# A change to a kernel

A Trainium2 kernel in raw Bass. Each change is traced through the code before it is run; then its result is given, and at the end why.

## The inputs

From the reference program:

~~~python
D_MODEL = 1024
BATCH = 1
SEQ = 1024
DEPTH = 2
POOL_WINDOWS = (2, 4, 8, 16)
POOL_GROUPS = len(POOL_WINDOWS)
POOL_WIDTH = D_MODEL // 2
POOL_GROUP_DIM = POOL_WIDTH // POOL_GROUPS
DIFF_HEADS = 4
DIFF_WIDTH = D_MODEL - POOL_WIDTH
DIFF_VDIM = DIFF_WIDTH // DIFF_HEADS
DIFF_QKDIM = DIFF_VDIM // 2
AB_IN = POOL_WIDTH + 3 * DIFF_WIDTH
Q_BLOCK = 128
ROPE_THETA = 10000.0
MLSTM_HEADS = 4
MLSTM_V_WIDTH = D_MODEL
MLSTM_VDIM = MLSTM_V_WIDTH // MLSTM_HEADS
MLSTM_QKDIM = MLSTM_VDIM // 2
MLSTM_QK_WIDTH = MLSTM_HEADS * MLSTM_QKDIM
MLSTM_IN = 2 * MLSTM_QK_WIDTH + 2 * MLSTM_V_WIDTH + 2 * MLSTM_HEADS
MLSTM_CONV = 4
MLSTM_CHUNK = 64
D_FF = 2816
FFN_CONV = 3
N_EVEN = (DEPTH + 1) // 2
N_ODD = DEPTH // 2
RMS_EPS = 1e-6
NEG_INF = -1e30
kernel_name = 'hybrid_pool_diffattn_mlstm_convffn'
~~~

The reference program's inputs, by name, type and shape:

~~~text
x: float32 [1, 1024, 1024]
positions: int32 [1, 1024]
ab_norm_g: float32 [1, 1024]
ab_w_in: float32 [1, 1024, 2048]
pool_w: float32 [1, 4, 128, 128]
pool_scale: float32 [1, 512]
q_norm_g: float32 [1, 64]
k_norm_g: float32 [1, 64]
lambda_q1: float32 [1, 64]
lambda_k1: float32 [1, 64]
lambda_q2: float32 [1, 64]
lambda_k2: float32 [1, 64]
subln_g: float32 [1, 128]
ab_w_out: float32 [1, 1024, 1024]
ml_norm_g: float32 [1, 1024]
ml_w_in: float32 [1, 1024, 3080]
ml_conv_w: float32 [1, 4, 1024]
ml_conv_b: float32 [1, 1024]
ml_gate_b: float32 [1, 8]
ml_out_norm_g: float32 [1, 1024]
ml_w_out: float32 [1, 1024, 1024]
ffn_norm_g: float32 [2, 1024]
ffn_w_up: float32 [2, 1024, 5632]
ffn_conv_w: float32 [2, 3, 5632]
ffn_conv_b: float32 [2, 5632]
ffn_w_down: float32 [2, 2816, 1024]
~~~

## The kernel

This version passes the check below. Parts that the changes do not touch are left out, as marked.

~~~python
import math
from contextlib import ExitStack
import concourse.bass as bass
from concourse import mybir
import numpy as np
F32 = mybir.dt.float32
F32R = mybir.dt.float32r
I32 = mybir.dt.int32
ALU = mybir.AluOpType
ACT = mybir.ActivationFunctionType
AX = mybir.AxisListType.X
P = 128
D = 1024
S = 1024
KC = D // P
TB = S // P
HALF = 512
SQ = S // 4
FIRST = 3 * P
HEADS = 4
# ... lines 21 to 24 left out
FC = DFF // P
N_PROD = 7
DOWN_ORDER = (FC - 2, 0, 1, 2, 3, FC - 1)
DOWN_SIZES = (4, 2)
LAST = len(DOWN_SIZES) - 1
PAIR0 = 4
# ... lines 31 to 38 stand in the diff
EPS = 1e-6
NEG = -1e30
LAM_INIT = 0.8 - 0.6 * math.exp(-0.3 * 0)
ROPE_THETA = 10000.0
QSCALE = QKD ** -0.5
MSCALE = P ** -0.5
# ... lines 45 to 72 left out
def program(nc, x_in, pos_in, wall, pool_w, params, lam4, consts, scratch, gated_rows, out):
    with ExitStack() as ctx:
# ... lines 75 to 125 left out
        on = at("o_normed", [P, TB, P], F32, r_res + 4 * K4)
# ... lines 127 to 218 left out
        def half(*key):
# ... lines 220 to 327 left out
        def act_stat(act, ph):
# ... lines 329 to 333 left out
            act.activation(sqt[:, :].rearrange("p (i a) -> p i a", i=TB), src, ACT.Copy).then_inc(stat_act[ph], 1)
            act.wait_ge(stat_pe[ph], 2)
            act.activation(rbc[:, :], dn[:, 0, :], ACT.Copy).then_inc(stat_act[ph], 1)
        def act_stat_factors(act, ph):
# ... lines 338 to 342 left out
            act.activation(sqt[:, :].rearrange("p (i a) -> p i a", i=TB), src, ACT.Copy).then_inc(stat_act[ph], 1)
        def act_stat_rows(act, ph):
            act.wait_ge(stat_pe[ph], 2)
            act.activation(rbc[:, :], dn[:, 0, :], ACT.Copy).then_inc(stat_act[ph], 1)
# ... lines 347 to 352 left out
        def act_norm_high(act, ph, c, X, src, ready, value):
            act.wait_ge(ready, value)
            act.activation(X[0][:, c, :], src, ACT.Copy, scale=pc(PC_NORM + ph * KC + c)).then_inc(xt_hi[ph], 1)
# ... lines 356 to 365 left out
        def dve_norm(dve, ph, c, X, src):
            dve.wait_ge(xt_hi[ph], c + 1)
            dve.scalar_tensor_tensor(X[1][:, c, :], src, pc(PC_NORM + ph * KC + c), X[0][:, c, :].bitcast(F32),
                                     ALU.mult, ALU.subtract).then_inc(xt_lo[ph], 1)
# ... lines 370 to 456 left out
        def act_copy_stat(act, g, m):
# ... lines 458 to 461 left out
            act.activation(std[:, 16 * m:16 * m + 16], sums, ACT.Copy).then_inc(xt_free, 1)
# ... lines 463 to 472 left out
        def act_wide(act, g):
# ... lines 474 to 479 left out
            act.activation(wide_rows(g)[:, :].rearrange("p (i a) -> p i a", i=16), src, ACT.Copy).then_inc(wide, 1)
# ... lines 481 to 526 left out
        def sp_tables(sp):
# ... lines 528 to 531 left out
            for t, table in ((1, cosT), (0, sinT)):
                packed = scratch[t, :, 0:SQ].rearrange("(s f) j -> f s j", s=4)
                for a in range(4):
                    to = table[32 * a:32 * a + 32, :].rearrange("f (s j) -> f s j", s=4)
                    sp.dma_start(to, packed).then_inc(tab_in, 16)
# ... lines 537 to 645 left out
        def act_OT_half(act, h, t):
            key = ("OT", h, t)
            xt_filled(act, key)
            act.activation(cat0[:, POOL_G + h, t * HALF:(t + 1) * HALF], xt, ACT.Copy, scale=sub8[:, 0:1]).then_inc(xt_free, 1)
# ... lines 650 to 657 left out
        def act_OT_last(act):
            act.wait_ge(ot_pe, 1)
            act.activation(cat0[:, POOL_G + HEADS - 1, :], pj[:, 0, :], ACT.Copy, scale=sub8[:, 0:1]).then_inc(pj_free[0], 1)
        def pool_group(t):
            return POOL_G - 1 - t
        def pe_PW(pe, t):
# ... lines 664 to 667 left out
            for half in range(2):
                o = half_take(pe, ("PW", t, half))
                pe.matmul(o, pwt[:, g * P:(g + 1) * P], prr[:, half * HALF:(half + 1) * HALF], start=True, stop=True).then_inc(pw_done, 1)
        def act_PW(act, t, halves=(0, 1)):
            g = pool_group(t)
            for half in halves:
                act.wait_ge(pw_done, 2 * t + half + 1)
                half_done(act.activation(cat0[:, g, half * HALF:(half + 1) * HALF], bank(("PW", t, half)), ACT.Copy,
                                         scale=pc(PC_POOL + g)), ("PW", t, half))
        def dve_pool(dve, t, part):
# ... lines 678 to 709 left out
            dve.tensor_tensor(prr[:, 0:w - 1], src[:, PAD:PAD + w - 1], pu[:, PAD:PAD + w - 1], ALU.subtract).then_inc(pool_r, 1)
# ... lines 711 to 798 left out
        def act_copyT(act, h, i, g):
# ... lines 800 to 808 left out
            act.activation(wT[:, idx % 2, 0:width], xt[:, 0:width], ACT.Copy).then_inc(xt_free, 1)
        def act_PV(act, h, i):
# ... lines 811 to 816 left out
            act.activation(osb[:, i, :], po, ACT.Copy, scale=rinv[:, r:r + 1]).then_inc(o_copy, 1)
# ... lines 818 to 838 left out
        def act_first_cut(act, n):
            act.wait_ge(first_in[n], 16)
            act.activation(whi[:, n, 0:FIRST], raw[:, n, 0:FIRST], ACT.Copy).then_inc(first_high, 1)
        def dve_first_cut(dve, n):
            dve.wait_ge(first_high, n + 1)
            dve.tensor_tensor(wlo[:, n, 0:FIRST], raw[:, n, 0:FIRST], whi[:, n, 0:FIRST].bitcast(F32),
                              ALU.subtract).then_inc(first_ready, 1)
        def act_rest_cut(act, n, at0=FIRST):
            act.wait_ge(w_in[n], 16)
            act.activation(whi[:, n, at0:D], raw[:, n, at0:D], ACT.Copy).then_inc(w_high, 1)
        def dve_rest_cut(dve, n, at0=FIRST):
            dve.wait_ge(w_high, td(n + 1))
            dve.tensor_tensor(wlo[:, n, at0:D], raw[:, n, at0:D], whi[:, n, at0:D].bitcast(F32),
                              ALU.subtract).then_inc(w_ready, 1)
        def act_mixer0(act):
# ... lines 854 to 866 left out
            def angles():
                act.wait_ge(s_pos, 16)
                act.activation(ang[:, :], posi[:, 0:SQ], ACT.Copy, scale=posi[:, SQ:SQ + 1].bitcast(F32)).then_inc(turn_in, 1)
                act.wait_ge(turn_in, 1)
                act.activation(turni[:, :], ang[:, :], ACT.Copy, scale=1.0 / (2 * math.pi)).then_inc(turn_in, 1)
# ... lines 872 to 1153 left out
        def act_cat(act, l, c, X, src):
            act.activation(X[0][:, c, :], src, ACT.Copy).then_inc(cat_hi[l], 1)
        def dve_cat(dve, l, q, c, X, src):
            dve.wait_ge(cat_hi[l], q + 1)
            dve.tensor_tensor(X[1][:, c, :], src, X[0][:, c, :].bitcast(F32), ALU.subtract).then_inc(cat_lo[l], 1)
# ... lines 1159 to 1183 left out
        def act_out_chunk(act, f, c):
# ... lines 1185 to 1189 left out
            if c % 2 == 0:
                evacuated(act, j)
                act.activation(f.X[0][:, c, 0:HALF], res[:, c, 0:HALF], ACT.Copy, scale=gain(f, c)).then_inc(xt_hi[ph], 1)
                act.wait_ge(t1_made, f.l * KC // 2 + c // 2 + 1)
                act.activation(f.X[0][:, c, HALF:S], f.t1[c // 2], ACT.Copy, scale=gain(f, c)).then_inc(xt_hi[ph], 1)
# ... lines 1195 to 1197 left out
        def act_pair_base(act, f, p):
            if p:
                act.wait_ge(tt_made, f.l * SUMS + 3 * p - 1)
            evacuated(act, jobs[f"out{f.l}", 2 * p])
            act.activation(rbc[:, :], res[:, 2 * p, :], ACT.Copy, scale=gain(f, 2 * p)).then_inc(t_base, 1)
        def act_pair_high(act, f, p):
            act.wait_ge(tt_made, f.l * SUMS + 3 * p + 3)
# ... lines 1205 to 1233 left out
        def dve_out_low(dve, f, c):
            ph = 2 * f.l + 1
            evacuated(dve, jobs[f"out{f.l}", c])
            if c % 2 == 0:
                dve.tensor_tensor(f.t1[c // 2], res[:, c, HALF:S], res[:, c, 0:HALF], ALU.subtract).then_inc(t1_made, 1)
                for half, x in enumerate((res[:, c, 0:HALF], f.t1[c // 2])):
                    dve.wait_ge(t1_made, f.l * KC // 2 + c // 2 + 1)
                    dve.wait_ge(xt_hi[ph], 3 * (c // 2) + half + 1)
                    at0 = half * HALF
                    dve.scalar_tensor_tensor(f.X[1][:, c, at0:at0 + HALF], x, gain(f, c), f.X[0][:, c, at0:at0 + HALF].bitcast(F32),
                                             ALU.mult, ALU.subtract).then_inc(xt_lo[ph], 1)
            else:
# ... lines 1246 to 1249 left out
                dve.scalar_tensor_tensor(f.X[1][:, c, :], res[:, c, :], gain(f, c), f.X[0][:, c, :].bitcast(F32),
                                         ALU.mult, ALU.subtract).then_inc(xt_lo[ph], 1)
        def dve_pair_sums(dve, f, p):
# ... lines 1253 to 1260 left out
            dve.scalar_tensor_tensor(t3, res[:, c, HALF:S], gain(f, c), rbc[:, HALF:S],
                                     ALU.mult, ALU.subtract).then_inc(tt_made, 1)
            dve.wait_ge(tt_made, f.l * SUMS + 3 * p + 1)
            dve.tensor_tensor(t2, t3, rbc[:, 0:HALF], ALU.add).then_inc(tt_made, 1)
            dve.wait_ge(tt_made, f.l * SUMS + 3 * p + 2)
            dve.scalar_tensor_tensor(t4, res[:, c, 0:HALF], gain(f, c), t2,
                                     ALU.mult, ALU.subtract).then_inc(tt_made, 1)
        def dve_pair_low(dve, f, p):
            dve.wait_ge(tt_hi, f.l * KC // 2 + p + 1)
            for at0, src in f.whole[p]:
                to = slice(at0, at0 + src.shape[1])
                ins = dve.tensor_tensor(f.tl[:, p, to], src, f.th[:, p, to].bitcast(F32), ALU.subtract)
# ... lines 1273 to 1290 left out
        t1_made, t_base, tt_made, tt_hi, tt_lo = (sem(x) for x in ("t1_made", "t_base", "tt_made", "tt_hi", "tt_lo"))
        c_high, c_ready, s_made, prod_done = (sem(x) for x in ("c_high", "c_ready", "s_made", "prod_done"))
        p1_copied, parts = sem("p1_copied"), sem("parts")
        center, taps, silu_done, gated = (sem(x) for x in ("center", "taps", "silu_done", "gated"))
        act_hi, act_lo = sem("act_hi"), sem("act_lo")
        a_out, dn_full, down_added = (sem(x) for x in ("a_out", "dn_full", "down_added"))
        STAGES = 4
        a_in = [sem(f"a_in{i}") for i in range(STAGES)]
        SH = 8
        STAGED = [p for p in range(len(DOWN_ORDER)) if DOWN_ORDER[p] < FC - 2]
        FIRST_PRODS = ("a11", "s1", "a12", "s4", "s2", "s3", "a22")
        PRODS = ("a11", "s2", "s3", "s1", "a22", "a12", "s4")
# ... lines 1303 to 1311 left out
        ALL_PARTS = len(FIRST_PARTS) + len(PARTS) * (FC - 1)
        def block_parts(m):
            shared = ("v22", "v21", "v12") if m >= N_BLOCK - 2 else ()
            return ("u1",) * (m >= 2) + ("u2",) + shared + ("e22", "c22", "e21", "a11", "c12")
        def block_part(m, name):
# ... lines 1317 to 1327 stand in the diff
            def __init__(self, l):
                self.l = l
                self.X = (XB, XA)[l]
                self.T0 = (T_FFN0, T_FFN1)[l]
                self.T1 = self.T0 + 2 * FC
# ... lines 1333 to 1348 left out
                self.ab = at(f"ffn_gated{l}", [P, 2, S], F32, r_m1)
                self.a = [self.ab[:, i, :] for i in range(2)]
                hi, lo = (at(f"act_{x}_buf{l}", [P, 4, S], F32R, far + o * K4) for x, o in (("hi", 0), ("lo", 8)))
                late = [at(f"act_last{l}_{i}", [P, S], F32R, r)[:, :] for i, r in enumerate((far + 14 * K4, far + 15 * K4, near + 7 * K4, near + 15 * K4))]
                self.hi = [hi[:, i, :] for i in range(4)] + late[0:4:2]
                self.lo = [lo[:, i, :] for i in range(4)] + late[1:4:2]
                self.stage = at(f"act_stage{l}", [P, 2 * STAGES, S], F32, near)
                self.pair_stage = [at(f"pair_stage{l}_{i}", [P, 7 * HALF], F32, r) for i, r in enumerate((near, far + 4 * K4))]
# ... lines 1357 to 1360 left out
                self.pair = [(halves[2 * i], halves[2 * i + 1]) for i in range(4)]
                self.u = [at(f"down_u{l}_{i}", [P, 2, HALF], F32, r) for i, r in enumerate((r_rbc, r_m1))]
# ... lines 1363 to 1372 left out
            def g_tile(self, j):
                return self.T0 + 2 * j + (j == 0) + DOWN_SIZES[0] * (j >= FC)
            def u_tile(self, j):
                return self.T0 + 2 * j + (j != 0) + DOWN_SIZES[0] * (j >= FC)
# ... lines 1377 to 1412 left out
        def act_cut(act, f, t):
# ... lines 1414 to 1416 left out
            if t < 2 * W_RING:
                act.wait_ge(tile_done, td(f.T0 - W_RING + t // 2 + 1))
            elif first <= t < first + 2 * W_RING:
                act.wait_ge(tile_done, td(f.T1 + DOWN_SIZES[0] - W_RING + (t - first) // 2 + 1))
            else:
                act.wait_ge(prod_done, f.l * N_PROD * N_UP + t - 2 * W_RING + 1)
            if name[0] == "a":
                raw_landed(act, f.g_tile(j) if name == "a22" else f.u_tile(j))
            else:
                act.wait_ge(s_made, f.l * 4 * N_UP + 4 * j + int(name[1]))
            act.activation(f.cut(t, whi), f.source(j, name), ACT.Copy).then_inc(c_high, 1)
        def pool_low(pool, f, j, name):
            t = prod(j, name) - 1
            pool.wait_ge(c_high, f.l * N_PROD * N_UP + t + 1)
            pool.tensor_tensor(f.cut(t, wlo), f.source(j, name), f.cut(t, whi).bitcast(F32), ALU.subtract).then_inc(c_ready, 1)
        def pool_s1(pool, f, j):
            raw_landed(pool, f.g_tile(j))
            if j:
                pool.wait_ge(c_ready, f.l * N_PROD * N_UP + prod(j - 1, "s4"))
# ... lines 1436 to 1438 left out
        def pool_s2(pool, f, j):
            raw_landed(pool, f.u_tile(j))
            pool.wait_ge(s_made, f.l * 4 * N_UP + 4 * j + 1)
            if j:
                pool.wait_ge(c_ready, f.l * N_PROD * N_UP + prod(j - 1, "s2"))
            pool.tensor_tensor(wsum[1][:, :], wsum[0][:, :], f.source(j, "a11"), ALU.subtract).then_inc(s_made, 1)
        def pool_s3(pool, f, j):
            raw_landed(pool, f.g_tile(j))
            raw_landed(pool, f.u_tile(j))
            if j:
                pool.wait_ge(c_ready, f.l * N_PROD * N_UP + prod(j - 1, "s3"))
            pool.tensor_tensor(wsum[2][:, :], f.source(j, "a11"), f.source(j, "a21"), ALU.subtract).then_inc(s_made, 1)
        def pool_s4(pool, f, j):
            pool.wait_ge(s_made, f.l * 4 * N_UP + 4 * j + 3)
            pool.wait_ge(c_ready, f.l * N_PROD * N_UP + prod(j, "s1"))
            pool.tensor_tensor(wsum[0][:, :], f.source(j, "a12"), wsum[1][:, :], ALU.subtract).then_inc(s_made, 1)
        def pe_room(pe, f, j, name):
# ... lines 1456 to 1467 left out
            else:
                pe.wait_ge(parts, l * LAYER_PARTS + part(j - 1, {"a11": "c11", "s1": "c12", "s2": "u2", "s3": "c21"}[name]))
# ... lines 1470 to 1479 left out
        def pe_product(pe, f, j, name):
            t = prod(j, name) - 1
            pe.wait_ge(c_ready, f.l * N_PROD * N_UP + t + 1)
# ... lines 1483 to 1491 left out
            ins.then_inc(prod_done, 1)
# ... lines 1493 to 1498 left out
        def pe_down(pe, f, c, d, inner):
            size, n = DOWN_SIZES[c], chunk_tile(f, c, d)
# ... lines 1501 to 1503 left out
            if inner[0] == 0:
# ... lines 1505 to 1507 left out
                elif e == 1:
                    pe.wait_ge(parts, f.l * LAYER_PARTS + part(FC - 1, "c12"))
                elif e == 2:
                    pe.wait_ge(silu_done, f.l * FC + FC)
                elif e == 3:
                    pe.wait_ge(gated, f.l * FC + FC)
                elif c == LAST and d < 4:
                    pe.wait_ge(parts, f.l * LAYER_PARTS + block_part(N_BLOCK - 1, ("a11", "u2", "e21", "c12")[d]))
                else:
                    pe.wait_ge(down_added, f.l * KC * len(DOWN_SIZES) + e - 3)
            sides = ((0,), (1,)) if f.l and c == LAST and d == KC - 1 else ((0, 1),)
            for side in sides:
                for i in inner:
                    p = chunk_at(c) + i
                    pe.wait_ge(act_lo, f.l * AC + act_at(p) + 1)
                    at0 = P * size * (d % per) + P * i
                    for q, (w, x) in enumerate(((whi, f.hi), (whi, f.lo), (wlo, f.hi))):
# ... lines 1525 to 1529 left out
        def pe_block(pe, f, m, name):
            l, j, c = f.l, FC + m, m // 2
            t = prod(j, name) - 1
            pe.wait_ge(c_ready, l * N_PROD * N_UP + t + 1)
# ... lines 1534 to 1538 left out
            elif name == "a22":
                pe.wait_ge(parts, l * LAYER_PARTS + block_part(m, "e22"))
            elif name == "s4":
                pe.wait_ge(parts, l * LAYER_PARTS + block_part(m, "c22"))
            elif m == 0:
                pe.wait_ge(down_added, l * KC * len(DOWN_SIZES) + KC - 3 + ("a11", "s2", "s3", "s1").index(name))
            else:
                pe.wait_ge(parts, l * LAYER_PARTS + block_part(m - 1, {"a11": "a11", "s2": "u2", "s3": "e21", "s1": "c12"}[name]))
            more = name in ("a12", "a22", "s4")
# ... lines 1548 to 1555 stand in the diff
                                        start=(not more and q == 0 and i == 0), stop=(q == 1 and i == 2), skip_group_check=more)
            ins.then_inc(prod_done, 1)
        def pe_ffn(pe, l):
            f = Ffn_of[l]
            for name in FIRST_PRODS:
                pe_product(pe, f, 0, name)
                if name == "s4":
                    pe_stat(pe, 2 * l + 1, 0)
                if name == "s2":
# ... lines 1565 to 1568 left out
            for i in range(DOWN_SIZES[0]):
                for d in (0, 1):
                    pe_down(pe, f, 0, d, (i,))
            for d in range(2, KC):
                pe_down(pe, f, 0, d, range(DOWN_SIZES[0]))
            for m in range(N_BLOCK):
                for name in PRODS:
                    pe_block(pe, f, m, name)
            for d in range(KC):
                pe_down(pe, f, LAST, d, range(DOWN_SIZES[LAST]))
        def dve_u2(dve, f, j):
            dve.wait_ge(prod_done, f.l * N_PROD * N_UP + prod(j, "s2"))
            dve.wait_ge(p1_copied, f.l * (FC + 2) + j + 1)
            dve.tensor_tensor(f.v[0][:, :], f.B, f.v[0][:, :], ALU.add).then_inc(parts, 1)
        def dve_u3(dve, f, j):
            dve.wait_ge(prod_done, f.l * N_PROD * N_UP + prod(j, "s3"))
            dve.wait_ge(parts, f.l * LAYER_PARTS + part(j, "u2"))
            dve.tensor_tensor(f.v[1][:, :], f.E, f.v[0][:, :], ALU.add).then_inc(parts, 1)
        def dve_c22(dve, f, j):
            dve.wait_ge(prod_done, f.l * N_PROD * N_UP + prod(j, "s1"))
# ... lines 1589 to 1593 left out
        def dve_c21(dve, f, j):
            dve.wait_ge(prod_done, f.l * N_PROD * N_UP + prod(j, "a22"))
# ... lines 1596 to 1602 left out
        def dve_c11(dve, f, j):
            dve.wait_ge(prod_done, f.l * N_PROD * N_UP + prod(j, "a12"))
# ... lines 1605 to 1610 left out
        def dve_c12(dve, f, j):
            dve.wait_ge(prod_done, f.l * N_PROD * N_UP + prod(j, "s4"))
# ... lines 1613 to 1621 left out
            dve.wait_ge(center, f.l * 2 * FC + 2 * j + m + 1)
            dve.wait_ge(parts, f.l * LAYER_PARTS + part(j, ("hg", "hu")[m]))
            dve.scalar_tensor_tensor(y[:, 2:S], h[:, 0:S - 2], f.tap(j, m, 0), y[:, 2:S], ALU.mult, ALU.add).then_inc(taps, 1)
            dve.wait_ge(taps, f.l * 4 * FC + 4 * j + 2 * m + 1)
            dve.scalar_tensor_tensor(y[:, 1:S], h[:, 0:S - 1], f.tap(j, m, 1), y[:, 1:S], ALU.mult, ALU.add).then_inc(taps, 1)
        def dve_gated(dve, f, j):
# ... lines 1628 to 1634 stand in the diff
            b11, b12, b21, b22 = (f.ab[:, i, h * HALF:(h + 1) * HALF] for i in range(2) for h in range(2))
            at0 = f.l * SUMS + 3 * (KC // 2) + 4 * r
            dve.wait_ge(a_out, 16 * (f.l * A_OUT + out_at(PAIR0 + 2 * r + 1)))
            dve.tensor_tensor(b22, b22, b12, ALU.subtract).then_inc(tt_made, 1)
            dve.wait_ge(tt_made, at0 + 1)
            dve.tensor_tensor(b12, b12, b11, ALU.subtract).then_inc(tt_made, 1)
            dve.wait_ge(tt_made, at0 + 2)
# ... lines 1642 to 1654 stand in the diff
            dve.wait_ge(parts, f.l * LAYER_PARTS + block_part(m, name))
        def dve_block_prod(dve, f, m, name):
            dve.wait_ge(prod_done, f.l * N_PROD * N_UP + prod(FC + m, name))
        def dve_block(dve, f, m):
            u = f.u[m % 2][:, :, :]
            if m >= 2:
                dve_block_prod(dve, f, m, "a11")
                dve_block_done(dve, f, m - 2, "u2")
                dve_block_add(dve, f, m, "u1", u, f.block_room("a11"))
            dve_block_prod(dve, f, m, "s2")
# ... lines 1665 to 1667 left out
            else:
                dve.wait_ge(p1_copied, f.l * (FC + 2) + FC + m + 1)
                dve.wait_ge(down_added, f.l * KC * len(DOWN_SIZES) + KC)
            dve_block_add(dve, f, m, "u2", u, f.block_room("s2"))
            if m >= N_BLOCK - 2:
                dve_block_done(dve, f, m, "u2")
                for row, half in ((1, 1), (1, 0), (0, 1)):
                    to = f.res_of(m, row, half)
                    dve.tensor_tensor(to, u, to, ALU.add).then_inc(parts, 1)
# ... lines 1677 to 1694 stand in the diff
            dve.wait_ge(act_hi, f.l * AC + act_at(p) + 1)
            dve.tensor_tensor(f.lo[p], f.gated_source(p), f.hi[p].bitcast(F32), ALU.subtract).then_inc(act_lo, 1)
        def act_p1(act, f, j):
            act.wait_ge(prod_done, f.l * N_PROD * N_UP + prod(j, "a11"))
            if j:
                act.wait_ge(parts, f.l * LAYER_PARTS + part(j - 1, "c12"))
            act.activation(f.v[0][:, :], f.A, ACT.Copy).then_inc(p1_copied, 1)
# ... lines 1702 to 1709 left out
        def act_silu(act, f, j):
            act.wait_ge(taps, f.l * 4 * FC + 4 * j + 2)
            if j:
                act.wait_ge(gated, f.l * FC + j)
            act.activation(f.sg[:, :], f.y[0], ACT.Silu).then_inc(silu_done, 1)
# ... lines 1715 to 1721 stand in the diff
                act.wait_ge(prod_done, f.l * N_PROD * N_UP + prod(FC - 1, "a22"))
            else:
                act.wait_ge(prod_done, f.l * N_PROD * N_UP + N_PROD * (N_UP - 2))
            act.activation(f.hi[p], f.gated_source(p), ACT.Copy).then_inc(act_hi, 1)
        def act_block_u(act, f, m):
# ... lines 1727 to 1757 stand in the diff
            elif n < f.T1 + DOWN_SIZES[0]:
                act.wait_ge(tile_done, td(n - W_RING + 1))
            else:
                act.wait_ge(prod_done, f.l * N_PROD * N_UP + N_PROD * N_UP - 4 + 2 * (n - f.T1 - DOWN_SIZES[0] - 2 * N_BLOCK))
            raw_landed(act, n)
            act.activation(whi[:, n % W_RING, :], raw[:, n % RAW_RING, :], ACT.Copy).then_inc(w_high, 1)
        def pool_down_low(pool, n):
            pool.wait_ge(w_high, td(n + 1))
            pool.tensor_tensor(wlo[:, n % W_RING, :], raw[:, n % RAW_RING, :], whi[:, n % W_RING, :].bitcast(F32),
                               ALU.subtract).then_inc(w_ready, 1)
        def dve_down(dve, f, c, d):
            n, e = chunk_tile(f, c, d), KC * c + d
            parts_of = 2 if f.l and c == LAST and d == KC - 1 else 1
            for t in range(parts_of):
# ... lines 1772 to 1777 left out
                half = slice(t * S // parts_of, (t + 1) * S // parts_of)
                dve.tensor_tensor(res[:, d, half], f.room(e)[:, half], res[:, d, half], ALU.add).then_inc(down_added, 1)
        def down_final(f, d):
            return down_added, f.l * KC * len(DOWN_SIZES) + KC * LAST + d + 1
        def dve_ffn(dve, l):
# ... lines 1783 to 1793 left out
            dve_u2(dve, f, 1)
            dve_u3(dve, f, 1)
            dve_taps(dve, f, 0, 1)
            dve_gated(dve, f, 0)
            for j in range(1, FC - 1):
# ... lines 1799 to 1804 stand in the diff
                dve_c11(dve, f, j)
                dve_taps(dve, f, j, 0)
                if j >= PAIR0 + 2 and j % 2 == 0:
                    dve_pair_t(dve, f, (j - PAIR0 - 2) // 2)
# ... lines 1809 to 1818 stand in the diff
            dve_c11(dve, f, j)
            dve_gated_low(dve, f, 1)
            dve_c12(dve, f, j)
            dve_gated_low(dve, f, 2)
            dve_gated_low(dve, f, 3)
            dve_hg(dve, f, j)
            dve_hu(dve, f, j)
            dve_taps(dve, f, j, 0)
            dve_taps(dve, f, j, 1)
            dve_gated(dve, f, j)
# ... lines 1829 to 1835 stand in the diff
            f, ph = Ffn_of[l], 2 * l + 1
            act_cut(act, f, 2 * W_RING)
            act_stat_factors(act, ph)
            act_cut(act, f, N_PROD)
            act_stat_rows(act, ph)
# ... lines 1841 to 1860 left out
            for p in range(DOWN_SIZES[0]):
                act_gated_high(act, f, p)
                if p == 0:
                    act_down_high(act, f, f.T1 + 1)
            act_center(act, f, FC - 1, 0)
            act_down_high(act, f, f.T1 + 2)
# ... lines 1867 to 1901 stand in the diff
            job(kind + "_m", 0)
        for h in range(HEADS):
            job("o0", h)
            job("o1", h)
            if h < HEADS - 1:
# ... lines 1907 to 1911 left out
        def raw_free(sp, m):
            for f in Ffn_of:
                for j in ((m - f.T0) // 2, (m - f.T0 - DOWN_SIZES[0]) // 2):
                    if 0 <= j < N_UP and m == f.u_tile(j):
                        sp.wait_ge(c_ready, f.l * N_PROD * N_UP + prod(j, "a12"))
                        sp.wait_ge(s_made, f.l * 4 * N_UP + 4 * j + 4)
                        return
                    if 0 <= j < N_UP and m == f.g_tile(j):
                        sp.wait_ge(c_ready, f.l * N_PROD * N_UP + prod(j, "a22"))
                        sp.wait_ge(s_made, f.l * 4 * N_UP + 4 * j + 3)
                        return
            sp.wait_ge(w_ready, td(m + 1))
        def sp_load(sp, n):
            if n >= RAW_RING:
                raw_free(sp, n - RAW_RING)
            sp.dma_start(raw[:, n % RAW_RING, :], wall[n, :, :]).then_inc(w_in[n % RAW_RING], 16)
        def pool_cut(pool, n, s, per):
            if n == T_MIX1:
                pool.wait_ge(prod_done, N_PROD * N_UP)
            elif n >= W_RING:
                pool.wait_ge(tile_done, td(n - W_RING + 1))
            pool_cut_free(pool, n, s, per)
        def pool_cut_free(pool, n, s, per):
            r, w = s % RAW_RING, s % W_RING
            pool.wait_ge(w_in[r], per)
            pool.tensor_tensor(whi[:, w, :], raw[:, r, :], ones[:, 0:1].to_broadcast([P, D]), ALU.mult).then_inc(w_high, 1)
            pool.wait_ge(w_high, td(n + 1))
            pool.tensor_tensor(wlo[:, w, :], raw[:, r, :], whi[:, w, :].bitcast(F32), ALU.subtract).then_inc(w_ready, 1)
        def sp_gated_out(sp, f, j):
# ... lines 1941 to 1948 stand in the diff
            eng.wait_ge(a_out, 16 * (f.l * A_OUT + out_at(i)))
            eng.dma_start(f.gated_source(p), gated_rows[i // 2, :, i % 2 * S:(i % 2 + 1) * S]).then_inc(a_in[q], 16)
# ... lines 1951 to 1961 stand in the diff
            for n in range(f.T1, f.T1 + 3):
                sp_load(sp, n)
            sp.wait_ge(prod_done, l * N_PROD * N_UP + prod(FC - 1, "s1"))
            for q in range(STAGES - 1):
                gated_in(sp, f, q)
            for n in range(f.T1 + 3, f.T1 + FC):
                sp_load(sp, n)
        def pool_ffn(pool, l):
# ... lines 1970 to 1974 left out
            pool_low(pool, f, 0, "a11")
# ... lines 1976 to 1981 left out
            pool_low(pool, f, 0, "s2")
            pool_low(pool, f, 0, "s3")
            pool_low(pool, f, 0, "a22")
            for j in range(1, N_UP):
                if j == FC:
                    for n in range(f.T1, f.T1 + DOWN_SIZES[0]):
                        pool_down_low(pool, n)
                pool_low(pool, f, j, "a11")
                pool_s1(pool, f, j)
                pool_s2(pool, f, j)
                pool_low(pool, f, j, "s2")
# ... lines 1993 to 1999 left out
            for n in range(f.T1 + DOWN_SIZES[0] + 2 * N_BLOCK, f.T1 + FC):
# ... lines 2001 to 2206 left out
        def act_first_wide(act):
            act.wait_ge(stat_dve[2], 1)
            src = rstd[:, 0:TB].rearrange("p (i a) -> p i a", a=1).to_broadcast([P, TB, P])
            act.activation(sqt[:, :].rearrange("p (i a) -> p i a", i=TB), src, ACT.Copy).then_inc(stat_act[2], 1)
        def act_first_rbc(act):
            act.wait_ge(stat_pe[2], 2)
            act.activation(rbc[:, :], dn[:, 0, :], ACT.Copy).then_inc(stat_act[2], 1)
# ... lines 2214 to 2337 left out
        def pe_HT(pe, h):
            for half in range(2):
                pe.wait_ge(hn_done, 2 * h + half + 1)
# ... lines 2341 to 2391 left out
        def act_sig(act, h, half):
            evacuated(act, job1(f"o{half}", h))
            act.activation(so[:, half, :], so[:, half, :], ACT.Sigmoid).then_inc(m_sig, 1)
        def act_gates(act):
            act.wait_ge(g_turned, 1)
            act.activation(g_in[:, :], g_ps, ACT.Copy).then_inc(g_turned, 1)
# ... lines 2398 to 2504 left out
        def dve_gates_carry(dve):
# ... lines 2506 to 2516 left out
            dve.tensor_tensor(g_dlog[:, :], g_mp[:, :], g_mx[:, :], ALU.subtract).then_inc(g_dve, 1)
        def dve_gates_tables(dve):
# ... lines 2519 to 2523 left out
            dve.tensor_tensor(g_den[:, :], g_ncm[:, :], g_b[:, :], ALU.subtract).then_inc(g_dve, 1)
# ... lines 2525 to 2569 left out
        def dve_HT(dve, h, half):
            key = (f"HT{half}", h)
            src = ax_full(dve, key)
            dve.wait_ge(m_sig, 2 * h + half + 1)
            dve.scalar_tensor_tensor(cat1[:, 2 * h + half, :], src, pc(PC_OUTG + 2 * h + half), so[:, half, :],
                                     ALU.mult, ALU.mult).then_inc(m_cat, 1)
            dve.wait_ge(m_cat, 2 * h + half + 1)
# ... lines 2577 to 2644 left out
        def sp_layer1(sp):
            sp.dma_start(cst[:, :], consts[1, :, P:(1 + N_CB) * P]).then_inc(s_const, 16)
            for n in range(T_MIX1, T_OUT1 + 4):
                if n == tile1("o0", 0) + 3:
                    sp.wait_ge(g_act, 6)
                    for at0, table in ((0, g_ncm), (32, g_scale)):
                        to = scratch[KC, at0:at0 + HEADS, :].rearrange("h (c t) -> (h c) t", c=TB)
                        sp.dma_start(to, table[:, :]).then_inc(s_rows_out, 16)
# ... lines 2653 to 2740 left out
        def _(act):
# ... lines 2742 to 2753 left out
            for t in range(2):
                act.wait_ge(added, value + t)
                half = slice(t * HALF, (t + 1) * HALF)
# ... lines 2757 to 2794 left out
        part = np.concatenate([first[k] for k in ks], 1)
# ... lines 2796 to 2839 left out
def kernel(**inputs):
# ... lines 2841 to 2858 left out
    scratch = nc.dram_tensor("scratch", (KC + 1, P, S), F32).ap()
    gated_rows = nc.dram_tensor("gated_rows", (FC // 2, P, 4 * S), F32).ap()
# ... lines 2861 to 2865 left out
~~~

## The check

Each version is built for the chip and then run in the instruction-level simulator with its race detector on. The run must end, and the outputs must be finite and agree with the reference within bounds. A version can fail by a data race, a semaphore race, a deadlock, NaN or inf, wrong values, a read of memory that it has not written, or a refusal by the build. The simulator fills memory that was never written with NaN and refuses most reads of bytes that still belong to an earlier tile. The race detector takes semaphore waits and drains, with what follows from them, as order. Queue order serves between TensorE's matmuls and transposes, except in the row-tile case below; on another engine it does not order a compute instruction's write after an earlier compute instruction's read, whatever the distance. It also counts as data races, when nothing orders them, two engines on one PSUM bank and 32-partition quadrant, reads included; two matmuls from different row tiles of one tiling mode into one bank and quadrant; and two Pool instructions in which different Q7 cores both read or both write the same 16 partitions, the cores being counted from each operand's start partition. A wait on an engine's compute instruction covers its earlier compute instructions. Most reads of SBUF or PSUM bytes last written under another tensor's name are refused, padding included.

## Change 1, to the kernel above

~~~diff
--- before.py
+++ after.py
@@ -31,8 +31,8 @@
 N_PAIR = 8
 N_BLOCK = N_PAIR
 N_UP = FC + N_BLOCK
-AC = len(DOWN_ORDER) + N_PAIR
-A_OUT = FC - 2 + N_PAIR
+AC = len(DOWN_ORDER) + 2 * N_PAIR
+A_OUT = FC - 2 + 2 * N_PAIR
 SUMS = 3 * (KC // 2) + 4 * N_PAIR
 ML_DV = 256
 ML_CONV = 4
@@ -1317,11 +1317,11 @@
             return ALL_PARTS + sum(len(block_parts(i)) for i in range(m)) + block_parts(m).index(name) + 1
         LAYER_PARTS = block_part(N_BLOCK - 1, "c12")
         def act_at(p):
-            return p if p < DOWN_SIZES[0] else p + N_PAIR
-        def pair_at(q):
-            return DOWN_SIZES[0] + q
+            return p if p < DOWN_SIZES[0] else p + 2 * N_PAIR
+        def pair_at(q, part):
+            return DOWN_SIZES[0] + 2 * q + part
         def out_at(j):
-            return j + 1 + max(0, (j - PAIR0) // 2)
+            return j + 1 + 2 * max(0, (j - PAIR0) // 2)
         def chunk_at(c):
             return sum(DOWN_SIZES[:c])
         class Ffn:
@@ -1548,8 +1548,8 @@
             room = f.block_room(name)
             for d in range(2):
                 for q in range(2):
-                    if name == "a11" and d == 0:
-                        pe.wait_ge(act_lo, l * AC + pair_at(2 * c + q) + 1)
+                    if name in ("a11", "s2") and d == 0:
+                        pe.wait_ge(act_lo, l * AC + pair_at(2 * c + q, name == "s2") + 1)
                     at0 = (2 * d + q) * P
                     for i, (w, x) in enumerate(((whi, 0), (whi, 1), (wlo, 0))):
                         ins = pe.matmul(room[:, d * HALF:(d + 1) * HALF], f.cut(t, w)[:, at0:at0 + P], f.pair_block(2 * c + q, x, name),
@@ -1628,7 +1628,7 @@
             dve.wait_ge(silu_done, f.l * FC + j + 1)
             dve.wait_ge(taps, f.l * 4 * FC + 4 * j + 4)
             if j >= 2:
-                before = out_at(j - 2) if j < PAIR0 + 2 else out_at(j - 2 - j % 2 + 1) + 1
+                before = out_at(j - 2) if j < PAIR0 + 2 else out_at(j - 1 - j % 2) + 2
                 dve.wait_ge(a_out, 16 * (f.l * A_OUT + before))
             dve.tensor_tensor(f.a[j % 2], f.sg[:, :], f.y[1], ALU.mult).then_inc(gated, 1)
         def dve_pair_t(dve, f, r):
@@ -1642,13 +1642,12 @@
             dve.tensor_tensor(b11, b11, b22, ALU.add).then_inc(tt_made, 1)
             dve.wait_ge(tt_made, at0 + 3)
             dve.tensor_tensor(b21, b21, b11, ALU.subtract).then_inc(tt_made, 1)
-        def dve_pair_split(dve, f, q):
-            dve.wait_ge(act_hi, f.l * AC + pair_at(q) + 1)
+        PIECE = ((0, 3 * HALF), (3 * HALF, 7 * HALF))
+        def dve_pair_low_half(dve, f, q, half):
+            a, b = PIECE[half]
+            dve.wait_ge(act_hi, f.l * AC + pair_at(q, half) + 1)
             hi, lo = f.pair[(q + 2) % 4]
-            src = f.pair_stage[q == 1]
-            for i, (a, b) in enumerate(((0, 3 * HALF), (3 * HALF, 7 * HALF))):
-                ins = dve.tensor_tensor(lo[i], src[:, a:b], hi[i].bitcast(F32), ALU.subtract)
-            ins.then_inc(act_lo, 1)
+            dve.tensor_tensor(lo[half], f.pair_stage[q == 1][:, a:b], hi[half].bitcast(F32), ALU.subtract).then_inc(act_lo, 1)
         def dve_block_add(dve, f, m, name, to, room):
             dve.tensor_tensor(to, room.rearrange("p (a s) -> p a s", a=2), to, ALU.add).then_inc(parts, 1)
         def dve_block_done(dve, f, m, name):
@@ -1677,18 +1676,21 @@
                 dve_block_done(dve, f, m, "v12")
             dve_block_prod(dve, f, m, "s3")
             dve_block_add(dve, f, m, "e22", f.res_of(m, 1, 1), f.block_room("s3"))
-            if m + 2 < N_PAIR:
-                dve_pair_split(dve, f, m + 2)
-            elif m == N_BLOCK - 2:
-                for p in range(DOWN_SIZES[0], len(DOWN_ORDER)):
-                    dve_gated_low(dve, f, p)
             dve_block_prod(dve, f, m, "s1")
             dve_block_done(dve, f, m, "e22")
             dve_block_add(dve, f, m, "c22", f.res_of(m, 1, 1), f.block_room("s1"))
+            if m + 2 < N_PAIR:
+                dve_pair_low_half(dve, f, m + 2, 0)
+            elif m == N_BLOCK - 2:
+                dve_gated_low(dve, f, DOWN_SIZES[0])
             dve_block_prod(dve, f, m, "a22")
             dve_block_add(dve, f, m, "e21", f.res_of(m, 1, 0), f.block_room("a22"))
             dve_block_prod(dve, f, m, "a12")
             dve_block_add(dve, f, m, "a11", f.res_of(m, 0, 0), f.block_room("a12"))
+            if m + 2 < N_PAIR:
+                dve_pair_low_half(dve, f, m + 2, 1)
+            elif m == N_BLOCK - 2:
+                dve_gated_low(dve, f, DOWN_SIZES[0] + 1)
             dve_block_prod(dve, f, m, "s4")
             dve_block_add(dve, f, m, "c12", f.res_of(m, 0, 1), f.block_room("s4"))
         def dve_gated_low(dve, f, p):
@@ -1715,7 +1717,7 @@
         def act_gated_high(act, f, p):
             if p in STAGED:
                 q = STAGED.index(p)
-                act.wait_ge(a_in[q], 16 * (f.l * (N_PAIR + 1 if q < 2 else 1) + 1))
+                act.wait_ge(a_in[q], 16 * (f.l * (N_PAIR + 1 if q < 2 else N_PAIR // 2 + 1) + (N_PAIR // 2 + 1 if q == 3 else 1)))
             else:
                 act.wait_ge(gated, f.l * FC + DOWN_ORDER[p] + 1)
             if p < DOWN_SIZES[0]:
@@ -1727,31 +1729,37 @@
             act.wait_ge(prod_done, f.l * N_PROD * N_UP + prod(FC + m, "a11"))
             room = f.block_room("a11").rearrange("p (a s) -> p a s", a=2)
             act.activation(f.u[m % 2][:, :, :], room, ACT.Copy).then_inc(p1_copied, 1)
-        def act_pair_load(act, f, q):
+        def act_pair_load(act, f, q, half):
             if q == 1:
                 act.wait_ge(gated, f.l * FC + FC)
+            elif q == 0:
+                act.wait_ge(prod_done, f.l * N_PROD * N_UP + N_PROD * FC)
+                act.wait_ge(act_lo, f.l * AC + DOWN_SIZES[0])
             else:
-                act.wait_ge(prod_done, f.l * N_PROD * N_UP + N_PROD * FC)
-                act.wait_ge(act_lo, f.l * AC + pair_at(q))
-            act.wait_ge(a_out, 16 * (f.l * A_OUT + out_at(PAIR0 + 2 * q + 1) + 1))
+                act.wait_ge(act_lo, f.l * AC + pair_at(q - 1 if q > 2 else 0, half) + 1)
+            act.wait_ge(a_out, 16 * (f.l * A_OUT + out_at(PAIR0 + 2 * q + 1) + 2 * half))
             row, to = gated_rows[PAIR0 // 2 + q], f.pair_stage[q == 1]
-            act.dma_start(to[:, 0:HALF], row[:, 0:HALF]).then_inc(a_in[q % 2], 16)
-            act.dma_start(to[:, HALF:7 * HALF], row[:, S:4 * S]).then_inc(a_in[q % 2], 16)
-        def act_pair_split(act, f, q):
-            act.wait_ge(a_in[q % 2], 16 * (f.l * (N_PAIR + 1) + 1 + 2 * (q // 2 + 1)))
+            if half:
+                act.dma_start(to[:, 3 * HALF:7 * HALF], row[:, 2 * S:4 * S]).then_inc(a_in[2 + q % 2], 16)
+            else:
+                act.dma_start(to[:, 0:HALF], row[:, 0:HALF]).then_inc(a_in[q % 2], 16)
+                act.dma_start(to[:, HALF:3 * HALF], row[:, S:2 * S]).then_inc(a_in[q % 2], 16)
+        def act_pair_split(act, f, q, half):
+            a, b = PIECE[half]
+            if half:
+                act.wait_ge(a_in[2 + q % 2], 16 * (f.l * (N_PAIR // 2 + 1) + (q % 2 == 0) + q // 2 + 1))
+            else:
+                act.wait_ge(a_in[q % 2], 16 * (f.l * (N_PAIR + 1) + 1 + 2 * (q // 2 + 1)))
             if q < 2:
                 act.wait_ge(prod_done, f.l * N_PROD * N_UP + N_PROD * FC)
                 act.wait_ge(act_lo, f.l * AC + DOWN_SIZES[0])
                 act.wait_ge(gated, f.l * FC + FC)
             elif q < 4:
                 act.wait_ge(tile_done, td(f.T1 + DOWN_SIZES[0]))
-                act.wait_ge(act_lo, f.l * AC + pair_at(2))
+                act.wait_ge(act_lo, f.l * AC + pair_at(2, 0))
             else:
                 act.wait_ge(prod_done, f.l * N_PROD * N_UP + N_PROD * (FC + q // 2 * 2 - 2))
-            hi, src = f.pair[(q + 2) % 4][0], f.pair_stage[q == 1]
-            for i, (a, b) in enumerate(((0, 3 * HALF), (3 * HALF, 7 * HALF))):
-                ins = act.activation(hi[i], src[:, a:b], ACT.Copy)
-            ins.then_inc(act_hi, 1)
+            act.activation(f.pair[(q + 2) % 4][0][half], f.pair_stage[q == 1][:, a:b], ACT.Copy).then_inc(act_hi, 1)
         def act_down_high(act, f, n):
             if n < f.T1 + W_RING:
                 act.wait_ge(prod_done, f.l * N_PROD * N_UP + N_PROD * FC - 4 + 2 * (n - f.T1))
@@ -1799,6 +1807,7 @@
                 if j > 1:
                     dve_u2(dve, f, j)
                     dve_u3(dve, f, j)
+                    dve_gated(dve, f, j - 1)
                 dve_c22(dve, f, j)
                 dve_c21(dve, f, j)
                 dve_hg(dve, f, j)
@@ -1809,10 +1818,10 @@
                 dve_c12(dve, f, j)
                 dve_hu(dve, f, j)
                 dve_taps(dve, f, j, 1)
-                dve_gated(dve, f, j)
             j = FC - 1
             dve_u2(dve, f, j)
             dve_u3(dve, f, j)
+            dve_gated(dve, f, j - 1)
             dve_c22(dve, f, j)
             dve_c21(dve, f, j)
             dve_gated_low(dve, f, 0)
@@ -1829,7 +1838,8 @@
             for d in range(KC):
                 dve_down(dve, f, 0, d)
                 if d in (3, 6):
-                    dve_pair_split(dve, f, d // 6)
+                    for half in range(2):
+                        dve_pair_low_half(dve, f, d // 6, half)
             for m in range(N_BLOCK):
                 dve_block(dve, f, m)
         def act_ffn(act, l):
@@ -1867,35 +1877,45 @@
             act_silu(act, f, FC - 1)
             act_center(act, f, FC - 1, 1)
             first = N_PROD * FC
-            act_pair_load(act, f, 0)
+            for half in range(2):
+                act_pair_load(act, f, 0, half)
             act_down_high(act, f, f.T1 + 3)
-            act_pair_load(act, f, 1)
+            for half in range(2):
+                act_pair_load(act, f, 1, half)
             act_cut(act, f, first)
             act_cut(act, f, first + 1)
-            act_pair_split(act, f, 0)
+            for half in range(2):
+                act_pair_split(act, f, 0, half)
             act_cut(act, f, first + 2)
             act_cut(act, f, first + 3)
-            act_pair_split(act, f, 1)
-            act_pair_load(act, f, 2)
+            for half in range(2):
+                act_pair_split(act, f, 1, half)
+            for half in range(2):
+                act_pair_load(act, f, 2, half)
             act_cut(act, f, first + 4)
             act_cut(act, f, first + 5)
             for m in range(N_BLOCK):
+                q = m + 2
                 for i in range(N_PROD):
                     t = first + N_PROD * m + i + 5
                     if first + 2 * W_RING <= t < N_PROD * N_UP:
                         act_cut(act, f, t)
                     if i == 0 and m < 2:
                         act_block_u(act, f, m)
-                    if i == 2 and m + 2 < N_PAIR:
-                        act_pair_split(act, f, m + 2)
-                    if i == 2 and m == N_BLOCK - 2:
+                    if i == 1 and 2 < q < N_PAIR:
+                        act_pair_load(act, f, q, 1)
+                    if i == 1 and q == N_PAIR:
+                        act.wait_ge(act_lo, f.l * AC + pair_at(N_PAIR, 0))
+                        gated_in(act, f, STAGES - 1)
+                    if i == 2 and q < N_PAIR:
+                        act_pair_split(act, f, q, 0)
+                    if i == 4 and q < N_PAIR:
+                        act_pair_split(act, f, q, 1)
+                    if i == 4 and q == N_PAIR:
                         for p in range(DOWN_SIZES[0], len(DOWN_ORDER)):
                             act_gated_high(act, f, p)
-                    if i == 5 and m + 3 < N_PAIR:
-                        act_pair_load(act, f, m + 3)
-                    if i == 5 and m == N_BLOCK - 3:
-                        act.wait_ge(act_lo, f.l * AC + pair_at(N_PAIR))
-                        gated_in(act, f, STAGES - 1)
+                    if i == 5 and q + 1 < N_PAIR:
+                        act_pair_load(act, f, q + 1, 0)
                     if m == N_BLOCK - 1 and i in (3, 5):
                         act_down_high(act, f, f.T1 + DOWN_SIZES[0] + 2 * N_BLOCK + i // 5)
         for kind in ("v0", "v1", "q", "k"):
@@ -1941,8 +1961,9 @@
             sp.wait_ge(gated, f.l * FC + j + 1)
             sp.dma_start(gated_rows[j // 2, :, j % 2 * S:(j % 2 + 1) * S], f.a[j % 2]).then_inc(a_out, 16)
         def sp_pair_out(sp, f, r):
-            sp.wait_ge(tt_made, f.l * SUMS + 3 * (KC // 2) + 4 * r + 4)
-            sp.dma_start(gated_rows[PAIR0 // 2 + r, :, 2 * S:4 * S], f.ab[:, :, :].rearrange("p a s -> p (a s)")).then_inc(a_out, 16)
+            for i in range(2):
+                sp.wait_ge(tt_made, f.l * SUMS + 3 * (KC // 2) + 4 * r + 3 + i)
+                sp.dma_start(gated_rows[PAIR0 // 2 + r, :, (2 + i) * S:(3 + i) * S], f.a[i]).then_inc(a_out, 16)
         def gated_in(eng, f, q):
             p = STAGED[q]
             i = DOWN_ORDER[p]
@@ -1951,11 +1972,11 @@
         def sp_ffn(sp, l):
             f = Ffn_of[l]
             for j in range(FC):
-                sp_load(sp, f.T0 + 2 * j)
                 if j >= 3:
                     sp_gated_out(sp, f, j - 3)
-                    if j - 3 > PAIR0 and j % 2 == 0:
-                        sp_pair_out(sp, f, (j - 3 - PAIR0) // 2)
+                sp_load(sp, f.T0 + 2 * j)
+                if j - 3 > PAIR0 and j % 2 == 0:
+                    sp_pair_out(sp, f, (j - 3 - PAIR0) // 2)
                 sp_load(sp, f.T0 + 2 * j + 1)
             sp_gated_out(sp, f, FC - 3)
             sp_pair_out(sp, f, N_PAIR - 1)
~~~

### Trace

1. Hunks in order.
- `AC`, `A_OUT`: two counts per pair. FC = 2816/128 = 22, so AC = 22, A_OUT = 36.
- `act_at`, `pair_at(q, part)`, `out_at`: rescaled.
- `pe_block`: extra `act_lo` wait at "s2".
- `dve_gated`: new `a_out` value.
- `dve_pair_low_half`: one `act_lo` increment per half, placed after c22 and a11 in `dve_block`.
- `act_gated_high`: `a_in` values.
- `act_pair_load`, `act_pair_split`: per half; half 1 on `a_in[2 + q % 2]`.
- `dve_ffn`: `dve_gated(j - 1)` moved after `dve_u3(j)`.
- `act_ffn`: block loop reordered.
- `sp_pair_out`: two DMAs; `sp_ffn`: `sp_gated_out` ahead of the first load.

2. `a_out` counts. SP order: G0..G5, P0a, P0b, G6, G7, P1a, P1b, ..., G19, P7a, P7b. G5 is 6 = `out_at(5)`, G6 is 9 = `out_at(6)` = 7+2, G19 is 20+14 = 34, P7b is 36 = A_OUT. The counts agree.

3. Do several DMAs on `a_out` fly together? The Trainium skill, "DMA: Bandwidth & Descriptors", states that with two DMAs in flight on one semaphore a wait for the first count can be met by increments of the second. A wait is therefore sound if no later DMA on that semaphore can have been issued before it passes, and it covers all that are in flight.
- P0a waits `tt_made` at0+3, P0b at0+4. Both follow `dve_pair_t`'s wait for `out_at(5)` = 6, so that wait precedes them.
- `dve_gated(6)`: `before` = `out_at(5)+2` = 8, covering both P0 halves. G6 waits `gated` 7, produced after that wait. Sound.
- `dve_gated(7)`: `out_at(7-1-1)+2` = 8, the same value. DVE has already waited for 8, so it is implied although G6 may be in flight.
- `dve_pair_t(1)` waits `out_at(7)` = 10, covering G6 and G7; P1a comes after it.
- j < 6: `dve_gated(2)` waits for 1 (G0), and G1 needs only `gated` 2. G1 is issued at SP trip j=4. Can G1 fly before DVE passes the wait for 1? This is taken up in step 4.

4. SP order for j < 6. Before the change: load(2j), G(j-3), load(2j+1). Now: G(j-3), load(2j), load(2j+1). SP trip 3 issues G0 after `gated` 1. Trip 4 issues G1 after `gated` 2, and between G0 and G1 stand loads 6 and 7, each behind `raw_free`.
- Before the change, loads 7 and 8 stood between them. Load 8 waited on `c_ready` and `s_made` of tile 8 - RAW_RING; RAW_RING is left out.
- Those waits chain through Pool, ACT cuts and `prod_done` to `parts`. In the old code `dve_gated(2)` came at the end of DVE trip 2; now it comes in trip 3 after `dve_u3(3)`.
- For G1 to be ordered after the wait in `dve_gated(2)`, SP must see a DVE result later than u3(3), such as c22(3), before G1.
- But products of j=3 need tiles T0+6 and T0+7. SP's waits before G1 concern tiles at most 7 - RAW_RING, that is j of 3 or less minus the ring. `c_ready` of a12 at j' needs `prod_done` of a few products earlier, at most trip j' < 3. No such path reaches DVE trip 3.
- In the old code the same test: G1 after load 8, which frees tile 8 - RAW_RING, j' = 4 - RAW_RING/2. Order needed a DVE instruction after `dve_gated(2)`, that is in trip 3. With j' at most 3 (ring of 2), `c_ready` of a22(3) needs products of trip 3 only up to earlier ones, and `pe_room` for those waits on `parts` of trip 2 ("c11", "c12", "u2", "c21"), all ahead of the old `dve_gated(2)`. So in the printed lines the old code has no order there either, and it passes. Step 3's criterion is then either met in unseen lines or stricter than the check.

5. Which other order could hold? G1 waits `gated` 2, from `dve_gated(1)`, which does not wait on `a_out`. Nothing printed puts G0's completion before G1's issue in either version. The wait for 1 at j=2 has the same shape before and after; lines 1783 to 1793 and the line under 1940 are left out or show no such wait. The change does not create this pair, so it cannot be charged to the change from the printed lines.

6. `act_pair_load` half 0 waits `out_at(5+2q)`, for q=0 the value 6, while later DMAs have gone. By then ACT has run `act_silu(21)`, which waits `gated` 21, from `dve_gated(20)`, which waited `out_at(19)+2` = 36, the layer total. All these `a_out` waits are implied, SP's in `gated_in` likewise through `prod(FC-1,"s1")` or as before.

7. `a_in` counts per layer. `a_in[0]`, `a_in[1]`: one `gated_in` plus 4 pairs x 2 = 9. `a_in[2]`: `gated_in(2)` plus q = 0,2,4,6 gives 5; split q=0 waits 2, q=6 waits 5. `a_in[3]`: q=1,3,5,7 wait 1..4, then `gated_in(3)` makes 5, and `act_gated_high` waits 5. All agree. Load (q+1,0) uses the other parity; load (q,1) at i=1 is split at i=4 before the next use. `gated_in(3)` at m=6 follows split (7,1) at m=5. No overlap.

8. STAGED: DOWN_ORDER = (20,0,1,2,3,21), so p = 1..4; p=4 is q=3. At m=6, i=1: ACT waits `act_lo` 4+16 = 20, low (7,1), done by DVE in block 5 after a12. Its source `pair_stage[0]` at `near` is then fully read. Highs p=4,5 run at i=4, giving `act_hi` 21, 22. `late` buffers at `near+7K4`, `near+15K4`: p=5 hi is `late[2]` at near+7K4, which follows `act_lo` 20.

9. Stage reuse. Load (2,half) waits `pair_at(0,half)+1` = 5, 6. Load (3,0) at m=0, i=5 waits `pair_at(2,0)+1` = 9, low (2,0). Load (3,1) at m=1, i=1 waits 10. Each half overwrites only the columns its low half read, and ACT's read is covered through `act_hi`. Load 0 waits `act_lo` 4, equal to the old `pair_at(0)`.

10. Deadlock? Block m: DVE low (q,0) follows s1(m) and needs split (q,0) at i=2, after the cut at t = 7m+7, which waits `prod_done` t-2W+1. With 2W = 6 (first+0..5 cut by hand) that is product 7m+2, s2(m). Split (q,1) at i=4 follows a cut needing 7m+4, s1(m). Load (q+1,0) at i=5 waits low (q,0), after s1(m). Load (q,1) at i=1 of block m waits low (q-1,1), after a12(m-1). PE a12(m), t=7m+5, was cut at i=0. No cycle. At m=6 DVE low p=4 waits the high at i=4, needing s1(6); a22's PSUM wait is e22, already done. s4 waits c22, issued before the low.

11. PE reads. Block m=1 end: pair 3 half 1 is ready after a12(1); block 2 (c=1) a11 waits `pair_at(2,0)+1` = 9 and 11, s2 waits 10 and 12. "a11" must lie in half 0; `pair_block` is left out. Layout b11, b21, b22 in half 0 fits a11. `pe_down` waits `act_at(4)+1` = 21.

12. Moved `dve_gated(j-1)`. It reads `f.sg`, `f.y[1]`; `act_silu(j)` waits `gated` j. The writer of y[1], `act_center`, is left out. `dve_pair_t` at trip 6 needs G5, which needs `gated` 6, now made early in trip 6; SP issues G5 at its trip 8 ahead of load 16, after loads 14, 15, which free tiles no later than trip 6. P0 stands before load 17, not needed before trip 7. No cycle shows. `sp_pair_out` P0a reads `f.a[0]` (b11, b12), final at at0+3; `b21 - b11` only reads b11.

13. Weighing. Counts, stage reuse and waits agree in the printed lines. The riskiest new access is `dve_gated(j-1)` reading y[1] later, against the unseen waits of `act_center`; among printed ones, the load (q,1) into `pair_stage[0]`, closed by `act.wait_ge(act_lo, ... pair_at(q - 1 if q > 2 else 0, half) + 1)`. The version is expected to pass.

Verdict before the run: it passes the check (chance of passing: 62 in 100).

### Result

The version passed the check. It also gave the right result on a Trainium2 chip.

## Why change 1 passed

A near version failed with a semaphore race:

~~~text
SemaphoreRace: DVE (I-18995) waits for semaphore $219 a_out >= 112, which can be met by SP (I-429) (incremented it to 112) and also by SP (I-431) (incremented it to 128): on hardware the wait may pass after either.
~~~

From that version to this one:

~~~diff
--- before.py
+++ after.py
@@ -1629,5 +1629,5 @@
             dve.wait_ge(taps, f.l * 4 * FC + 4 * j + 4)
             if j >= 2:
-                before = out_at(j - 2) if j < PAIR0 + 2 else out_at(j - 1 - j % 2) + 1 + j % 2
+                before = out_at(j - 2) if j < PAIR0 + 2 else out_at(j - 1 - j % 2) + 2
                 dve.wait_ge(a_out, 16 * (f.l * A_OUT + before))
             dve.tensor_tensor(f.a[j % 2], f.sg[:, :], f.y[1], ALU.mult).then_inc(gated, 1)
~~~

The easiest place to break is the `a_out` wait in `dve_gated`, since `sp_pair_out` now issues two DMAs per pair on that one semaphore. In layer 0, G0 to G5 bring `a_out` to 6 counts of 16; pair 0's DMA from `f.a[0]` makes 7 (112), its DMA from `f.a[1]` makes 8 (128).

The near version's `out_at(j - 1 - j % 2) + 1 + j % 2` gives 6 + 1 = 7 at j = 6, the 112 of the message. The second DMA waits only on `tt_made`, which `dve_pair_t` raises before `dve_gated(6)`, so it can be in flight with the first. I-429 and I-431 are likely those two DMAs, I-18995 likely that wait.

The rule is in the message and in the Trainium skill, "DMA: Bandwidth & Descriptors": with two DMAs in flight on one semaphore, the later one's engine completions can fill the earlier count. The near version on a chip: not run.

Here `+ 2` makes j = 6 wait for 8, covering both. The next DMA, G6, sits behind `sp.wait_ge(gated, f.l * FC + j + 1)`, met only after that wait. For odd j both formulas agree, and the value was already waited at j - 1.

The trace in hindsight. Step 3 decided it: `out_at(5)+2` = 8 covers both pair DMAs.

In step 6, "SP's ... likewise through `prod(FC-1,"s1")`" does not hold by way of `dve_gated(20)`: `dve_gated(20)` follows `dve_u3(21)`, and no printed wait puts `s1(21)` after it. SP's values 1, 2, 3 are implied by `sp_gated_out(19)`'s wait for `gated` 20, after `dve_gated(18)` waited for `out_at(17)+2` = 32.

Steps 4 and 5 left open the wait for 1 at j = 2 against G1; the pass shows no race reported there, and no printed line orders the two. Step 10 inferred `W_RING` = 3; step 11 rested on left-out `pair_block`, step 12 on left-out `act_center`. The pass settles these for the check.

To carry over. When one DMA is split into two that increment the same semaphore, recount every wait on it: a wait for a value between the two, while both can be in flight, is a race unless the waiter already knows that the first has landed, for example by an earlier wait of its own or through another engine's.
